# A change to a kernel

A Trainium2 kernel in Tile for eight cores. Each change is traced through the code before it is run; then its result is given, and at the end why.

## The inputs

From the reference program:

~~~python
D_MODEL = 1024
BATCH = 1
SEQ = 256
DEPTH = 2
CTX_LEN = 256
GRID_W = 64
HEAD_DIM = 64
ROPE_BASE = 10000.0
Q_BLOCK = 128
EPS = 1e-6
N_MOD = 9
N_BRANCH = 4
BRANCH_W = D_MODEL // 2
A_Q_HEADS = BRANCH_W // HEAD_DIM
A_KV_HEADS = 2
A_GROUP = A_Q_HEADS // A_KV_HEADS
B_CH = BRANCH_W
CONV_W = 31
C_HEADS = BRANCH_W // (2 * HEAD_DIM)
C_V_DIM = 2 * HEAD_DIM
D_GROUPS = 4
D_GROUP_CH = BRANCH_W // D_GROUPS
D_FF = 256 * ((8 * D_MODEL // 3 + 255) // 256)
ATTN_SCALE = HEAD_DIM ** -0.5
IN_SIZES = (A_Q_HEADS * HEAD_DIM, A_KV_HEADS * HEAD_DIM, A_KV_HEADS * HEAD_DIM,
            2 * B_CH,
            C_HEADS * 2 * HEAD_DIM, C_HEADS * 2 * HEAD_DIM, C_HEADS * C_V_DIM,
            D_GROUPS * D_GROUP_CH,
            N_BRANCH * D_MODEL)
IN_COLS = sum(IN_SIZES)
kernel_name = 'hybrid_prefix_dit_block'
_drawn_inputs = setup_float32
def setup_float32(seed: int = 0) -> dict:
    key = jax.random.key(0)
    ks = jax.random.split(key, 21)
    def nrm(k, shape, scale):
        return jax.random.normal(k, shape, jnp.float32) * scale
    return {
        'x': nrm(ks[0], (BATCH, SEQ, D_MODEL), 1.0),
        'c': nrm(ks[1], (BATCH, D_MODEL), 1.0),
        'ctx': nrm(ks[2], (BATCH, CTX_LEN, D_MODEL), 1.0),
        'c_ctx': nrm(ks[3], (D_MODEL,), 1.0),
        'ada_w': nrm(ks[4], (DEPTH, D_MODEL, N_MOD * D_MODEL), 0.5 * D_MODEL ** -0.5),
        'ada_b': nrm(ks[5], (DEPTH, N_MOD * D_MODEL), 0.01),
        'norm_g': 1.0 + nrm(ks[6], (DEPTH, 3, D_MODEL), 0.02),
        'ffn_w1': nrm(ks[7], (DEPTH, 2, D_MODEL, D_FF), D_MODEL ** -0.5),
        'ffn_w3': nrm(ks[8], (DEPTH, 2, D_MODEL, D_FF), D_MODEL ** -0.5),
        'ffn_w2': nrm(ks[9], (DEPTH, 2, D_FF, D_MODEL), D_FF ** -0.5),
        'w_in': nrm(ks[10], (DEPTH, D_MODEL, IN_COLS), D_MODEL ** -0.5),
        'qk_norm_a': 1.0 + nrm(ks[11], (DEPTH, 2, HEAD_DIM), 0.02),
        'conv_w': nrm(ks[12], (DEPTH, CONV_W, B_CH), CONV_W ** -0.5),
        'conv_b': nrm(ks[13], (DEPTH, B_CH), 0.01),
        'conv_ln_g': 1.0 + nrm(ks[14], (DEPTH, B_CH), 0.02),
        'conv_ln_b': nrm(ks[15], (DEPTH, B_CH), 0.01),
        'diff_lam': nrm(ks[16], (DEPTH, 4, HEAD_DIM), 0.1),
        'diff_subln_g': 1.0 + nrm(ks[17], (DEPTH, C_V_DIM), 0.02),
        'w_branch': nrm(ks[18], (DEPTH, N_BRANCH, BRANCH_W, D_MODEL), BRANCH_W ** -0.5),
        'w_out': nrm(ks[19], (DEPTH, D_MODEL, D_MODEL), D_MODEL ** -0.5),
        'final_g': 1.0 + nrm(ks[20], (D_MODEL,), 0.02),
    }
def setup_float32(seed=0):
    import zlib
    import numpy as np
    out = dict(_drawn_inputs(seed))
    spreads = {}
    factors = {'ada_b': 3.831,
     'norm_g': 6.366,
     'qk_norm_a': 8.0,
     'conv_b': 30.493,
     'conv_ln_g': 31.728,
     'conv_ln_b': 60.013,
     'diff_lam': 3.535,
     'diff_subln_g': 27.154,
     'final_g': 8.793}
    for name, (base, spread) in spreads.items():
        noise = np.random.default_rng([zlib.crc32(name.encode()), seed]).standard_normal(out[name].shape)
        drawn = base * np.exp(spread * noise) if base else spread * noise
        out[name] = jnp.asarray(drawn.astype(out[name].dtype))
    for name, factor in factors.items():
        out[name] = (out[name] * factor).astype(out[name].dtype)
    return out
def setup_inputs():
    return {k: jnp.asarray(v).astype(jnp.bfloat16) for k, v in setup_float32(0).items()}
~~~

## The kernel

This version passes the check below. Parts that the changes do not touch are left out, as marked.

~~~python
import math
import ml_dtypes
import numpy as np
import concourse.bass as bass
from concourse import mybir
from concourse.kernels.custom_comms import mesh
AF = mybir.ActivationFunctionType
OP = mybir.AluOpType
AX = mybir.AxisListType
BF = mybir.dt.bfloat16
F16 = mybir.dt.float16
F32 = mybir.dt.float32
I32 = mybir.dt.int32
SYNC = mybir.DependencyInfo(mybir.DependencyClass.Sync, mybir.DependencyReason.DATA)
RG = [list(range(8))]
EIGHT = ("core_a", "core_b", "hbm")
EPS = 1e-6
class _Event:
    def __init__(self):
        self.done, self.t = False, 0.0
    def set(self, t):
        self.done, self.t = True, t
class _Thread:
    def __init__(self, gen, prio, t):
        self.gen, self.prio, self.t = gen, prio, t
        self.need, self.end = None, _Event()
class _Order:
    BANKS = 7
    def __init__(self):
        self.free = {"P": 0.0, "A": 0.0, "V": 0.0, "G": 0.0}
        self.threads, self.cur = [], None
        self.banks = [0.0] * self.BANKS
    def spawn(self, gen, prio=None):
        th = _Thread(gen, self.cur.prio if prio is None else prio, self.cur.t if self.cur else 0.0)
        self._step(th)
        if not th.end.done:
            self.threads.append(th)
        return th.end
    def _step(self, th):
        old, self.cur = self.cur, th
        try:
            th.need = next(th.gen)
        except StopIteration:
            th.end.set(th.t)
        self.cur = old
    def cost(self, e, d, lat=0.08):
        th = self.cur
        st = max(th.t, self.free[e])
        self.free[e] = st + d
        th.t = st + d + (0.0 if e == "P" else lat)
    def fill(self, gap):
        n = int(min(gap, 4.0) / 0.27)
        for _ in range(n):
            self.keep_warm()
        self.free["P"] += 0.27 * n
    def run(self):
        while self.threads:
            best = None
            for th in self.threads:
                n = th.need
                if isinstance(n, _Event):
                    if not n.done:
                        continue
                    st = max(th.t, n.t)
                elif n == "bank":
                    if len(self.banks) <= (0 if th.prio < 3 else 2):
                        continue
                    st = max(th.t, min(self.banks))
                else:
                    st = max(th.t, self.free[n])
                k = (st + 0.02 * th.prio, th.prio)
                if best is None or k < best[0]:
                    best = (k, th, st)
            assert best is not None, [(t.prio, t.need) for t in self.threads]
            _, th, st = best
            if th.need == "P" and st - self.free["P"] > 0.8:
                self.fill(st - self.free["P"] - 0.4)
            if isinstance(th.need, _Event):
# ... lines 79 to 86 left out
    def __init__(self, order, key, eng, base, per):
        self.o, self.k, self.e, self.base, self.per = order, key, eng, base, per
    def __getattr__(self, name):
        fn = getattr(self.e, name)
        def call(*a, **kw):
            yield self.k
            fn(*a, **kw)
            n = max([int(np.prod(x.shape[1:])) for x in a if hasattr(x, "shape")])
            self.o.cost(self.k, self.base + self.per * n)
        return call
def input_shard_spec():
    return {
        "x": (None, EIGHT, None),
        "c": (None, EIGHT),
        "ctx": (None, EIGHT, None),
        "c_ctx": (EIGHT,),
        "ada_w": (None, EIGHT, None),
        "ffn_w1": (None, None, None, EIGHT),
        "ffn_w3": (None, None, None, EIGHT),
# ... lines 106 to 112 left out
def _tables():
    c16 = np.zeros((128, 4, 128), np.float16)
    c16[:, 0] = np.eye(128)
    c16[:, 1] = 1.0 / 1024
    for b in range(2):
        c16[b * 64:(b + 1) * 64, 2, b * 64:(b + 1) * 64] = 1.0 / 64
        for q in range(4):
            for j in range(16):
                m = b * 64 + q * 16 + j
                if q % 2 == 0:
                    c16[m + 16, 3, m] = -1.0
                else:
                    c16[m - 16, 3, m] = 1.0
    t = np.arange(256)
    row, col = (t // 64).astype(np.float32), (t % 64).astype(np.float32)
# ... lines 128 to 130 left out
    cs = np.stack([np.tile(np.cos(ang).T, (2, 1)), np.tile(np.sin(ang).T, (2, 1))], 1).astype(np.float32)
    i = np.arange(128)
    a = 2 * np.pi * (np.outer(i, i) % 128) / 128
    C, S = np.cos(a) / np.sqrt(128), np.sin(a) / np.sqrt(128)
# ... lines 135 to 140 left out
    dt_ = dt_.reshape(2, 2, 128, 256).transpose(2, 0, 1, 3)
    return c16, cs, dc.astype(np.float16), np.ascontiguousarray(dt_).astype(np.float16)
def kernel(tc, ins, outs):
    nc = tc.nc
    out = outs[0]
    pid = nc.partition_id()
    c16n, csn, dcn, dtn = _tables()
    c16_d = nc.inline_tensor(c16n, name="tab_c16")
    cs_d = nc.inline_tensor(csn, name="tab_cs")
    dc_d = nc.inline_tensor(dcn, name="tab_dc")
# ... lines 151 to 157 left out
    with es:
        cst = es.enter_context(tc.sbuf_pool(name="cst", bufs=1))
        wff = es.enter_context(tc.sbuf_pool(name="wff", bufs=2))
        wad = es.enter_context(tc.sbuf_pool(name="wad", bufs=2))
# ... lines 162 to 165 left out
        order = _Order()
        spawn, cost = order.spawn, order.cost
        V = _Eng(order, "V", nc.vector, 0.07, 0.00104)
        A = _Eng(order, "A", nc.scalar, 0.14, 0.00064)
        warm = pswarm.tile([128, 512], F32, name="warm")
        def keep_warm():
            nc.tensor.matmul(warm[:], ident, c16[:].rearrange("p a f -> p (a f)"), start=True, stop=True)
        order.keep_warm = keep_warm
        def bank():
            return psp.tile([128, 512], F32, name="ps")
        def ps():
            yield "bank"
            return bank()
        def rel(n=1):
            order.banks += [order.cur.t] * n
        def mm(o, lhsT, rhs, quarter=False, half=False, **kw):
            nc.tensor.matmul(o, lhsT, rhs, **kw)
            n = int(np.prod(rhs.shape[1:]))
            cost("P", max(n / 1950.0, 0.03) / (4 if quarter else 2 if half else 1))
        def wait(t):
            order.cur.t += t
            return
            yield
        dma = nc.sync.dma_start
        chain = []
        def wdma(out, in_, depth=2):
            i = nc.sync.dma_start(out=out, in_=in_)
            if len(chain) >= depth:
                tc.add_manual_dep(i.ins, chain[-depth].ins.name, SYNC, reason="weight pacing")
            chain.append(i)
        def bc(v):
            return v.unsqueeze(2).broadcast_to([128, 8, 32])
        def b3(ap):
            return ap.rearrange("p (c t) -> p c t", t=32)
        ccol = cst.tile([128, 2], BF, name="ccol")
        nc.gpsimd.dma_start(out=ccol[:, 0:1], in_=ins["c"].rearrange("o p -> p o"))
        nc.gpsimd.dma_start(out=ccol[:, 1:2], in_=ins["c_ctx"].rearrange("(p o) -> p o", o=1))
        xin = act.tile([64, 1024], BF, name="xin", tag="gt1", bufs=1)
        nc.scalar.dma_start(out=xin[0:32], in_=ins["x"][0])
        nc.scalar.dma_start(out=xin[32:64], in_=ins["ctx"][0])
        c16 = cst.tile([128, 4, 128], F16, name="c16")
        nc.scalar.dma_start(out=c16[:], in_=c16_d[:])
        ident, ones, blk, prot = (c16[:, i, :] for i in range(4))
        ada = {}
        def load_ada(l, j):
            t = wad.tile([128, 3072], BF, name="ada")
            for a in range(3):
                o = j * 3072 + a * 1024
                wdma(out=t[:, a * 1024:(a + 1) * 1024], in_=ins["ada_w"][l, :, o:o + 1024], depth=4 if not l and not j else 2)
            ada[l, j] = t
        load_ada(0, 0)
        pA = cst.tile([128, 128], BF, name="pA")
        pB = cst.tile([128, 128], BF, name="pB")
        nc.gpsimd.memset(pB[:], 0.0)
        dma(out=pA[0:72], in_=ins["ada_b"][0].rearrange("(r f) -> r f", f=128))
        dma(out=pA[72:120], in_=ins["norm_g"].rearrange("a b (r f) -> (a b r) f", f=128))
        dma(out=pA[120:128], in_=ins["final_g"].rearrange("(r f) -> r f", f=128))
        eps2 = cst.tile([2, 2, 256], BF, name="eps2")
        dma(out=eps2[:], in_=ep_d[:])
        ffw = {}
        small = []
        def one_small():
            if small:
                small.pop(0)()
        def load_ffn(l, i):
            w13 = wff.tile([128, 8, 2, 352], BF, name="w13")
            w2 = wff.tile([128, 3, 1024], BF, name="w2")
            s1 = ins["ffn_w1"][l, i].rearrange("(k p) f -> p k f", p=128)
            s3 = ins["ffn_w3"][l, i].rearrange("(k p) f -> p k f", p=128)
            for hk in range(2):
                ks = slice(hk * 4, hk * 4 + 4)
                wdma(out=w13[:, ks, 0, :], in_=s1[:, ks, :])
                wdma(out=w13[:, ks, 1, :], in_=s3[:, ks, :])
            s2 = ins["ffn_w2"][l, i]
            wdma(out=w2[:, 0:2, :], in_=s2[0:256].rearrange("(k p) f -> p k f", p=128))
            wdma(out=w2[0:96, 2, :], in_=s2[256:352])
            ffw[l, i] = (w13, w2)
        load_ffn(0, 0)
        def sm(**kw):
            small.append(lambda: dma(**kw))
        sm(out=pB[0:72], in_=ins["ada_b"][1].rearrange("(r f) -> r f", f=128))
        sm(out=pB[72:74], in_=ins["qk_norm_a"].rearrange("a b f -> a (b f)"))
        sm(out=pB[74:76], in_=ins["diff_subln_g"][:, :])
        for i, nm in enumerate(("conv_b", "conv_ln_g", "conv_ln_b")):
            sm(out=pB[76 + 2 * i:78 + 2 * i, 0:64], in_=ins[nm][:, :])
        for l in range(2):
            cw = ins["conv_w"][l]
            sm(out=pB[82 + 16 * l:97 + 16 * l, :].rearrange("j (o f) -> j o f", o=2),
               in_=cw[0:30].rearrange("(j o) f -> j o f", o=2))
            sm(out=pB[97 + 16 * l:98 + 16 * l, 0:64], in_=cw[30:31])
        dl = act.tile([128, 2, 4, 64], BF, name="dl", tag="gt0", bufs=1)
        sm(out=dl[:], in_=ins["diff_lam"].rearrange("a b f -> (a b f)").unsqueeze(0).broadcast_to([128, 512]).rearrange("p (a b f) -> p a b f", a=2, b=4))
        load_ada(0, 1)
        cs = cst.tile([128, 2, 256], F32, name="cs")
        sm(out=cs[:], in_=cs_d[:])
        csh = cst.tile([128, 2, 128], F32, name="csh")
        sm(out=csh[:], in_=cs_d[:, :, bass.ds((pid % 2) * 128, 128)])
        dct = cst.tile([128, 128], F16, name="dct")
        sm(out=dct[:], in_=dc_d[:, bass.ds(pid % 2, 1), :].rearrange("p a f -> p (a f)"))
        dtt = cst.tile([128, 2, 2, 256], F16, name="dtt")
        sm(out=dtt[:], in_=dt_d[:])
        cb = cst.tile([1, 2, 64], BF, name="cb")
        sm(out=cb[:], in_=ins["conv_b"].rearrange("(o l) f -> o l f", o=1))
        mixw = {}
        def load_mix(l):
            w = wmx.tile([128, 8, 1344], BF, name="win")
            s = ins["w_in"][l].rearrange("(k p) f -> p k f", p=128)
            o = 0
            def part(start, n):
                nonlocal o
                wdma(out=w[:, :, o:o + n], in_=s[:, :, bass.ds(start, n)])
                one_small()
                one_small()
                o += n
            part(pid * 64 + 768, 64)
            part(pid * 64 + 1280, 64)
            part((pid // 4) * 64 + 640, 64)
            part((pid // 2) * 128 + 2816, 128)
            part(pid * 64, 64)
            part((pid // 4) * 64 + 512, 64)
            part((pid // 2) * 128 + 1792, 128)
            part((pid // 2) * 128 + 2304, 128)
            part((pid // 2) * 128 + 3328, 128)
            for n in (1, 3, 0, 2):
                part(pid * 128 + 3840 + n * 1024, 128)
            wb = ins["w_branch"][l][:, :, bass.ds(pid * 128, 128)]
            aa = wmx.tile([128, 8, 128], BF, name="waa")
            bb = wmx.tile([128, 8, 128], BF, name="wbb")
            dd = wmx.tile([128, 8, 128], BF, name="wdd")
            cc = wmx.tile([128, 4, 128], BF, name="wcc")
            for t, n in ((bb, 1), (dd, 3), (aa, 0)):
                for h in range(2):
                    wdma(out=t[h * 64:h * 64 + 64], in_=wb[n].rearrange("(r p) f -> p r f", p=64))
            wdma(out=cc[:], in_=wb[2].rearrange("(r p) f -> p r f", p=128))
            wo = wmx.tile([128, 1024], BF, name="wo")
            wdma(out=wo[:], in_=ins["w_out"][l])
            mixw[l] = (w, aa, bb, cc, dd, wo)
        load_mix(0)
# ... lines 304 to 306 left out
        H = {s: cst.tile([128, 256], F32, name=f"h{s}") for s in (0, 1)}
        sil = cst.tile([128, 2], F32, name="silc")
        sc4 = cst.tile([128, 2, 2], F16, name="sc4")
        parT = cst.tile([128, 128], F32, name="parT")
        par2 = cst.tile([128, 128], F32, name="par2")
        GQ = cst.tile([128, 2], F32, name="gq")
        for s in (0, 1):
            yps[s] = cst.tile([128, 288], F16, name=f"yp{s}")
            nc.gpsimd.memset(yps[s][:], 0.0)
        def setup_a():
            yield from A.activation(sil[:], ccol[:], AF.Tanh, scale=0.5)
            yield from V.scalar_tensor_tensor(sil[:], sil[:], 1.0, ccol[:], OP.add, OP.mult)
            yield from V.tensor_scalar(sil[:], sil[:], 0.5, None, OP.mult)
            yield from V.tensor_copy(sc4[:, :, 0], sil[:])
            yield from V.tensor_tensor(sc4[:, :, 1], sil[:], sc4[:, :, 0], OP.subtract)
        def setup_x():
            p = yield from ps()
            yield "P"
            for k in range(8):
                mm(p[:, k * 64:(k + 1) * 64], xin[:, k * 128:(k + 1) * 128], ident[0:64, 0:64], start=True, stop=True)
            for s in (1, 0):
                yield from V.tensor_copy(b3(H[s][:]), p[:].rearrange("p (c t) -> p c t", t=64)[:, :, s * 32:s * 32 + 32])
# ... lines 329 to 335 left out
        def setup_b():
            p = yield from ps()
            yield "P"
            mm(p[:, 0:128], pB[:], ident, start=True, stop=True)
            yield from V.tensor_copy(par2[:], p[:, 0:128])
            rel()
            yield from V.tensor_scalar(GQ[:], par2[:, 72:74], 0.375, None, OP.mult)
        def lambdas(l):
            li = 0.8 - 0.6 * math.exp(-0.3 * l)
            pr = act.tile([128, 2, 64], F32, name="lpr", tag="t5h", bufs=6)
            dlv = dl[:, l].rearrange("p (a b) f -> p a b f", b=2)
            yield from V.tensor_tensor(pr[:], dlv[:, :, 0, :], dlv[:, :, 1, :], OP.mult)
            sm_ = act.tile([128, 2], F32, name="lsm")
            yield from V.tensor_reduce(sm_[:], pr[:], AX.X, OP.add)
            ex = act.tile([128, 2], F32, name="lex")
            yield from A.activation(ex[:], sm_[:], AF.Exp)
            lam = cst.tile([128, 1], F32, name=f"lam{l}")
# ... lines 353 to 355 left out
        def mix_consts(l):
            li = 0.8 - 0.6 * math.exp(-0.3 * l)
            sg = cst.tile([128, 1], F32, name=f"sg{l}")
            yield from V.tensor_scalar(sg[:], par2[:, 74 + l:75 + l], 1.0 - li, None, OP.mult)
            SG[l] = sg
            hg = cst.tile([64, 2], F32, name=f"hg{l}")
# ... lines 362 to 364 left out
            dg = act.tile([128, 16, 64], F16, name="dg", bufs=1)
            idt = act.tile([128, 64], F16, name="idt", bufs=1)
# ... lines 367 to 372 left out
        def mods(l, j):
# ... lines 374 to 379 left out
            mine = act.tile([128, 48], F32, name="mmine")
            yield from V.tensor_reduce(mine[:], p[:, 0:96].rearrange("p (f b) -> p f b", b=2), AX.X, OP.add)
            rel()
            ev = act.tile([128, 8, 48], F32, name="mev", bufs=1)
            mesh.tile_mesh_allgather_device(tc, ev[:], mine[:], "R p f -> S p R f", replica_groups=RG, stream="m")
            yield from wait(3.2 if (l, j) == (0, 0) else 5.5)
            red = act.tile([128, 3, 8, 2], F32, name="mred")
            yield from V.tensor_reduce(red[:].rearrange("p a b c -> p (a b c)"), ev[:].rearrange("p r f -> p f r"), AX.X, OP.add)
            bsrc = (parT if l == 0 else par2)[:, j * 24:(j + 1) * 24].rearrange("p (a b) -> p a b", b=8)
            m = cst.tile([128, 2, 3, 8], F32, name=f"mod{l}{j}")
            g = parT[:, 72 + (l * 3 + j) * 8:80 + (l * 3 + j) * 8]
            for s in (1, 0):
                yield from V.tensor_tensor(m[:, s], red[:, :, :, s], bsrc, OP.add)
                yield from V.scalar_tensor_tensor(m[:, s, 1, :], m[:, s, 1, :], 1.0, g, OP.add, OP.mult)
            yield from V.tensor_scalar(m[:, :, 2, :], m[:, :, 2, :], 0.5 if j == 1 else 0.25, None, OP.mult)
            MOD[l, j] = m
        def rsqrt(v, P, N, tag, bufs):
            y = act.tile([P, N], F32, name="rqa", tag=tag, bufs=bufs)
            yield from V.tensor_scalar(y[:].bitcast(I32), v.bitcast(I32), -0.5, 1597463007.0, OP.mult, OP.add)
            a = act.tile([P, N], F32, name="rqt", tag=tag, bufs=bufs)
            yield from V.tensor_tensor(a[:], y[:], y[:], OP.mult)
            yield from V.tensor_tensor(a[:], a[:], v, OP.mult)
            q = act.tile([P, N], F32, name="rqb", tag=tag, bufs=bufs)
            yield from V.scalar_tensor_tensor(q[:], a[:], -10.0 / 3, a[:], OP.add, OP.mult)
            yield from V.scalar_tensor_tensor(q[:], q[:], 5.0, y[:], OP.add, OP.mult)
            return q
        def rstd_of(h):
            sq = act.tile([128, 256], BF, name="nsq", tag="t5h", bufs=6)
            yield from A.activation(sq[:], h[:], AF.Square)
            p = yield from ps()
            yield "P"
            for k in range(8):
                mm(p[:, 0:32], ones, sq[:, k * 32:(k + 1) * 32], start=(k == 0), stop=False)
            mm(p[:, 0:32], eps2[:, 0, 0:128], eps2[:, 1, 0:32], start=False, stop=True)
            r = yield from rsqrt(p[:, 0:32], 128, 32, "rq32", 8)
            rel()
            return r
        def norm_ag(s, l, j):
            order.cur.prio = 0.2 * s if (l, j) != (0, 0) else 0.2 - 0.2 * s
            h = H[s]
            r = spawn(rstd_of_ev(h, rs_ := []))
            ha = act.tile([128, 256], F32, name="nha", tag="t1k", bufs=10)
            if (l, j) == (0, 0):
# ... lines 423 to 427 left out
                yield from V.tensor_tensor(b3(ha[:]), b3(ha[:]), bc(m[:, s, 1, :]), OP.mult)
            else:
                yield EV["mod", l, j]
                m = MOD[l, j]
# ... lines 432 to 435 left out
            n16 = act.tile([128, 256], F16, name="n16")
            yield from V.tensor_tensor(b3(n16[:]), b3(ha[:]), bc(m[:, s, 0, :]), OP.add)
            nt = act.tile([128, 8, 256], F16, name=f"nt{s}", bufs=1)
            mesh.tile_mesh_allgather_device(tc, nt[:], n16[:], "R p f -> S p R f", replica_groups=RG, stream=f"s{s}")
            NT[s] = nt[:].rearrange("p r (c t) -> p r c t", t=32)
            yield from wait(3.4)
            order.cur.prio = 1.2 if s == 0 else (1.0 if (l, j) in ((0, 0), (0, 1)) else 2.0)
        def rstd_of_ev(h, box):
            box.append((yield from rstd_of(h)))
        def half_add(s, send, i, p):
            rc = act.tile([128, 8, 128], F16, name=f"rc{s}", tag="ye", bufs=4)
            mesh.tile_mesh_alltoall_device(tc, rc[:], send[:], replica_groups=RG, stream=f"{'st'[i]}{s}")
            order.cur.prio = 0.2 * s
            yield from wait(2.6)
            yield "P"
            o = slice(i * 128, i * 128 + 128)
            for r in range(8):
                mm(p[:, o], ident, rc[:, r, :], start=(r == 0), stop=(r == 7))
            yield from V.tensor_tensor(H[s][:, o], H[s][:, o], p[:, o], OP.add)
        def evac1(send, p, d, s, l, j):
            o = send[:].rearrange("p s (c t) -> p c s t", t=32)[:, d % 4]
            i = p[:, (d % 2) * 256:(d % 2) * 256 + 256].rearrange("p (s t) -> p s t", t=32)
            g = MOD[l, j][:, s, 2, d:d + 1]
            if d % 2 == 0:
                yield from A.activation(o, i, AF.Copy, scale=g)
            else:
                yield from V.tensor_scalar(o, i, g, None, OP.mult)
        def evac2(send, p, d, s, l, j):
            e = spawn(evac1(send, p, d, s, l, j))
            yield from evac1(send, p, d + 1, s, l, j)
            yield e
            rel()
        def send_add(s, l, j, chunk, what):
            halves = []
            pr = []
            def finish(i, ends, send):
                for e in ends:
                    yield e
                if i:
                    EV[what, s, l, j // 2].set(order.cur.t)
                if not pr:
                    pr.append((yield from ps()))
                yield from half_add(s, send, i, pr[0])
            for i in range(2):
                send = act.tile([128, 8, 128], F16, name=f"sd{i}{s}", bufs=1)
                ends = []
                for jj in (2 * i, 2 * i + 1):
                    p = yield from ps()
                    yield "P"
                    for c in range(2):
                        chunk(p, c, 2 * jj + c)
                    ends.append(spawn(evac2(send, p, 2 * jj, s, l, j)))
                halves.append(spawn(finish(i, ends, send)))
            for e in halves:
                yield e
            rel()
        MS = (128, 128, 96)
        def ffn(s, l, i):
            yield EV["mod", l, 2 * i]
            w13, w2 = ffw[l, i]
            nt = NT[s]
            hh = act.tile([128, 3, 256], F16, name=f"hh{s}", bufs=1)
            def post(m, p):
                M = MS[m]
                st = act.tile([128, 256], F32, name="fsil", tag="t1k", bufs=10)
                yield from A.activation(st[0:M], p[0:M, 0:256], AF.Tanh, scale=0.5)
                yield from V.scalar_tensor_tensor(st[0:M], st[0:M], 1.0, p[0:M, 0:256], OP.add, OP.mult)
                yield from V.tensor_tensor(hh[0:M, m, :], st[0:M], p[0:M, 256:512], OP.mult)
                rel()
            ends = []
            for m in range(3):
                M = MS[m]
                p = yield from ps()
                for g in range(2):
                    yield "P"
                    for k in range(8):
                        mm(p[0:M, g * 256:(g + 1) * 256], w13[:, k, g, m * 128:m * 128 + M], nt[:, :, k, :],
                           start=(k == 0), stop=(k == 7))
                ends.append(spawn(post(m, p)))
            for e in ends:
                yield e
            def chunk(p, c, d):
                for m in range(3):
                    M = MS[m]
                    mm(p[:, c * 256:(c + 1) * 256], w2[0:M, m, d * 128:d * 128 + 128], hh[0:M, m, :],
                       start=(m == 0), stop=(m == 2))
            yield from send_add(s, l, 2 * i, chunk, "ffn")
        OA, OVA, OVC, OQA, OQC, OKC, OD, OG = 0, 128, 192, 320, 448, 576, 704, 832
        def conv_part(s, l, Y):
            w = mixw[l][0]
            nt = NT[s]
            p = yield from ps()
            yield "P"
            for k in range(8):
                mm(p[:, 0:256], w[:, k, OA:OA + 128], nt[:, :, k, :], start=(k == 0), stop=(k == 7))
            th = act.tile([64, 256], F32, name="cth", tag="t1k", bufs=10)
            yield from A.activation(th[:], p[64:128, 0:256], AF.Tanh, scale=0.5)
            yp = yps[s]
            yield from V.scalar_tensor_tensor(yp[0:64, 15:271], th[:], 1.0, p[0:64, 0:256], OP.add, OP.mult)
            rel()
            yield from A.copy(yp[64:128, 14:270], yp[0:64, 15:271])
            yield EV["const", l]
            p = yield from ps()
            yield "P"
            for t in range(2):
                o = p[:, t * 64:(t + 1) * 64]
                for j in range(16):
                    mm(o, yp[:, 2 * j + t * 128:2 * j + t * 128 + 128], DG[l][:, j, :], start=(j == 0), stop=False)
                mm(o, eps2[0:1, 1, 0:128], cb[0:1, l, :], start=False, stop=True)
            st = act.tile([128, 2, 2], F32, name="cst2", bufs=2)
            yc = act.tile([128, 128], F32, name="cyc", bufs=2)
            jk = act.tile([128, 64], F16, name="cjk", bufs=2)
            for t in range(2):
                yield from A.activation(jk[:], p[:, t * 64:(t + 1) * 64], AF.Square, accum_out=st[:, 1, t:t + 1])
            yield from V.tensor_reduce(st[:, 0, :], p[:, 0:128].rearrange("p (t f) -> p t f", t=2), AX.X, OP.add)
            ev = act.tile([128, 8, 4], F32, name="cev", bufs=2)
            mesh.tile_mesh_allgather_device(tc, ev[:], st[:].rearrange("p a t -> p (a t)"), "R p f -> S p R f", replica_groups=RG, stream="c")
            yield from A.copy(yc[:], p[:, 0:128])
            rel()
            yield from wait(2.6)
            s4 = act.tile([128, 2, 2], F32, name="cs4")
            yield from V.tensor_reduce(s4[:].rearrange("p a t -> p (a t)"), ev[:].rearrange("p r f -> p f r"), AX.X, OP.add)
            yield from V.tensor_scalar(s4[:], s4[:], 1.0 / 512, None, OP.mult)
            var = act.tile([128, 2], F32, name="cvar")
            yield from V.tensor_tensor(var[:], s4[:, 0, :], s4[:, 0, :], OP.mult)
            yield from V.tensor_tensor(var[:], s4[:, 1, :], var[:], OP.subtract)
            yield from V.tensor_scalar(var[:], var[:], 0.0, EPS, OP.max, OP.add)
            rs = yield from rsqrt(var[:], 128, 2, "rqc", 8)
            yield from V.tensor_scalar(rs[:], rs[:], 0.375, None, OP.mult)
            nm = act.tile([128, 2], F32, name="cnm")
            yield from V.scalar_tensor_tensor(nm[:], s4[:, 0, :], -1.0, rs[:], OP.mult, OP.mult)
            xn = act.tile([128, 2, 64], F16, name="cxn")
            for t in range(2):
                yield from A.activation(xn[:, t, :], yc[:, t * 64:(t + 1) * 64], AF.Identity, scale=rs[:, t:t + 1], bias=nm[:, t:t + 1])
            p = yield from ps()
            yield "P"
            for t in range(2):
                mm(p[0:64, t * 128:(t + 1) * 128], xn[:, t, :], ident, start=True, stop=True)
            th2 = act.tile([64, 256], F32, name="cth2", tag="t1k", bufs=10)
            u = act.tile([64, 256], F32, name="cu", tag="t1k", bufs=10)
            yield from A.activation(th2[:], p[0:64, 0:256], AF.Tanh, scale=hgb[l][:, 0:1], bias=hgb[l][:, 1:2])
            yield from V.tensor_scalar(u[:], p[0:64, 0:256], hgb[l][:, 0:1], hgb[l][:, 1:2], OP.mult, OP.add)
            rel()
            for a in range(2):
                ts = slice(a * 128, a * 128 + 128)
                yield from V.scalar_tensor_tensor(Y[0][a * 64:a * 64 + 64, 0:128], th2[:, ts], 1.0, u[:, ts], OP.add, OP.mult)
        def split(dst, src, lo):
            yield from A.copy(dst[0], src)
            if lo:
                yield from V.tensor_tensor(dst[1], src, dst[0], OP.subtract)
        def rope(src, n, cst_, lo, tag):
            hi = act.tile([128, n], F16, name="rhi" + tag, tag="t5h", bufs=6)
            p2 = yield from ps()
            yield from A.copy(hi[:], src)
            yield "P"
            mm(p2[:, 0:n], prot, hi[:], start=True, stop=not lo)
            if lo:
                lw = act.tile([128, n], F16, name="rlo" + tag, tag="t5h", bufs=6)
# ... lines 594 to 596 left out
            t1 = act.tile([128, n], F32, name="rt1" + tag, tag="t1k", bufs=10)
            t2 = act.tile([128, n], F32, name="rt2" + tag, tag="t1k", bufs=10)
# ... lines 599 to 602 left out
        def kv_tiles(l):
            if l not in KV:
                ka = act.tile([64, 512], F16, name="ka", bufs=1)
                kc = act.tile([128, 2, 512], F16, name="kc", bufs=1)
                v = act.tile([128, 4, 192], F16, name="v", bufs=1)
                KV[l] = (ka, kc, v)
            return KV[l]
        def values(s, l):
            w = mixw[l][0]
            nt = NT[s]
            _, _, v = kv_tiles(l)
            p = yield from ps()
            for t in range(2):
                yield "P"
                for k in range(8):
                    for q in range(4):
                        mm(p[q * 32:q * 32 + 32, t * 192:(t + 1) * 192], nt[:, t * 4 + q, k, :],
                           w[:, k, OVA:OVA + 192], quarter=True, start=(k == 0), stop=(k == 7), tile_position=(0, q * 32))
            yield from A.copy(v[:, 2 * s:2 * s + 2, :].rearrange("p a f -> p (a f)"), p[:, 0:384])
            rel()
        def gqa_qk(s, l, queries, box):
# ... lines 624 to 631 left out
            sq = act.tile([128, 256], BF, name="qsq", tag="t5h", bufs=6)
# ... lines 633 to 641 left out
            if queries:
                qa = act.tile([64, 256], F16, name=f"qa{s}", bufs=1)
                box["qa"] = qa
            if s == 0:
                qn = act.tile([128, 256], F32, name="qn", tag="t1k", bufs=10)
# ... lines 647 to 650 left out
                yield from V.tensor_tensor(qa[:], t1[0:64], t2[0:64], OP.add)
            else:
                yield from V.scalar_tensor_tensor(ka[:, so:so + 256], p[64:128, 0:256], gq[64:128], rs[64:128], OP.mult, OP.mult)
                if queries:
# ... lines 655 to 675 left out
        def diff_q(s, l, box):
            w = mixw[l][0]
            nt = NT[s]
            lo = l == 0
            qc = act.tile([128, 2, 128], F16, name=f"qc{s}", bufs=1)
            box["qc"] = qc
            p = yield from ps()
            yield "P"
            for k in range(8):
                mm(p[:, 0:128], w[:, k, OQC:OQC + 128], nt[:, bass.ds((pid % 2) * 4, 4), k, :],
                   start=(k == 0), stop=(k == 7))
            src = p[:, 0:128]
            if s == 0:
                t1, t2 = yield from rope(src, 128, csh, lo, "q")
                rel()
                yield from V.tensor_tensor(t1[:], t1[:], t2[:], OP.add)
                src = t1[:]
            yield from split((qc[:, 0, :], qc[:, 1, :]), src, lo)
            if s == 1:
                rel()
        def fourier(s, l, Y):
            w = mixw[l][0]
            nt = NT[s]
            p = yield from ps()
            yield "P"
            for k in range(8):
                mm(p[:, 0:256], w[:, k, OD:OD + 128], nt[:, :, k, :], start=(k == 0), stop=(k == 7))
            z = act.tile([128, 256], F16, name="dz", tag="t5h", bufs=6)
            yield from A.copy(z[:], p[:, 0:256])
            rel()
            p = yield from ps()
            yield "P"
            for t in range(2):
                mm(p[:, t * 128:(t + 1) * 128], z[:, t * 128:(t + 1) * 128], dct[:], start=True, stop=True)
            uv = act.tile([128, 2, 128], F16, name="duv", tag="t5h", bufs=6)
            yield from A.copy(uv[:].rearrange("p a f -> p (a f)"), p[:, 0:256])
            rel()
            p = yield from ps()
            yield "P"
            for half in range(2):
                n = 0
                for t in range(2):
                    for a in range(2):
                        mm(p[half * 64:half * 64 + 64, 0:128], uv[:, t, a * 64:(a + 1) * 64],
                           dtt[:, a, t, half * 128:half * 128 + 128], start=(n == 0), stop=(n == 3))
                        n += 1
            yield from A.copy(Y[0][:, 128:256], p[:, 0:128])
            rel()
        def gates(s, l, gt):
            w = mixw[l][0]
            nt = NT[s]
            for n in range(0, 4, 2):
                p = yield from ps()
                for a in range(2):
                    yield "P"
                    for k in range(8):
                        o = OG + (n + a) * 128
                        mm(p[:, a * 256:(a + 1) * 256], w[:, k, o:o + 128], nt[:, :, k, :], start=(k == 0), stop=(k == 7))
                yield from A.activation(gt[:, n:n + 2, :].rearrange("p a f -> p (a f)"), p[:], AF.Tanh, scale=0.5)
                rel()
        def softmax(p, nk):
            mx = act.tile([128, 1], F32, name="smx", bufs=6)
            yield from V.tensor_reduce(mx[:], p, AX.X, OP.max)
            yield from V.tensor_scalar(mx[:], mx[:], -0.125, None, OP.mult)
            e = act.tile([128, nk], F16, name=f"sme{nk}", bufs=4 if nk == 512 else 3)
            sm_ = act.tile([128, 1], F32, name="sms", bufs=6)
            yield from A.activation(e[:, 0:nk], p, AF.Exp, scale=0.125, bias=mx[:], accum_out=sm_[:])
            yield from V.reciprocal(sm_[:], sm_[:])
            return e, sm_
        def diag(sc, k=None):
            d = act.tile([128, 128], F16, name="sdg", bufs=6)
            yield from V.tensor_scalar(d[:], ident, sc, k, OP.mult, *([OP.mult] if k else []))
            return d
        def attend_c(s, l, box, Y):
            qc = box["qc"]
            _, kc, v = KV[l]
            k0 = 0 if s == 0 else 256
            nk = 512 - k0
            nt_ = nk // 128
            lo = l == 0
            got = {}
            def one(a):
                ap = slice(a * 64, a * 64 + 64)
                p = yield from ps()
                yield "P"
                terms = [(0, 0), (1, 0), (0, 1)] if lo else [(0, 0)]
                for i, (x, y) in enumerate(terms):
                    mm(p[:, 0:nk], qc[ap, x, :], kc[ap, y, k0:512], start=(i == 0), stop=(i == len(terms) - 1))
# ... lines 764 to 768 left out
                got[a] = e, (yield from diag(sm_[:]))
            x0 = spawn(one(0))
            yield from one(1)
            yield x0
            p = yield from ps()
            yield "P"
            for t in range(nt_):
                ts = slice(t * 128, t * 128 + 128)
                mm(p[:, ts], got[0][0][:, ts], got[0][1][:], start=True, stop=False)
                mm(p[:, ts], got[1][0][:, ts], got[1][1][:], start=False, stop=True)
            pt = act.tile([128, nk], F16, name=f"spt{s}", bufs=3)
# ... lines 780 to 785 left out
            sq = act.tile([128, 128], F32, name="osq", tag="t5h", bufs=6)
            ms = act.tile([128, 1], F32, name="oms")
            yield from A.activation(sq[:], p[:, 0:128], AF.Square, accum_out=ms[:])
            o16 = act.tile([128, 128], F16, name="o16")
# ... lines 790 to 799 left out
        def attend_a(s, l, box, Y, a):
            qa = box["qa"]
            ka, _, v = KV[l]
            k0 = 0 if s == 0 else 256
            nk = 512 - k0
            nt_ = nk // 128
# ... lines 806 to 813 left out
            for t in range(nt_):
                ts = slice(t * 128, t * 128 + 128)
                mm(p[:, ts], e[:, ts], d[:], start=True, stop=True)
            pt = act.tile([128, nk], F16, name=f"spt{s}", bufs=3)
# ... lines 818 to 826 left out
        def gather(s, Y, i):
            ye = act.tile([128, 8, 256], F16, name="ye", tag="ye", bufs=4)
            mesh.tile_mesh_allgather_device(tc, ye[:], Y[i][:], "R p f -> S p R f", replica_groups=RG, stream=f"{'es'[i]}{s}")
            yield from wait(3.2)
            return ye
        def packed(ps2, o, w, ye, c):
            for r in range(8):
                for a in range(2):
                    h = slice(a * 64, a * 64 + 64)
                    mm(ps2[a][:, o:o + 128], w[h, r, :], ye[h, r, c:c + 128], half=True, start=(r == 0), stop=(r == 7))
        def gate(g, gt, n, a, p):
            t = slice(a * 128, a * 128 + 128)
            yield from V.scalar_tensor_tensor(g[:, :, t], gt[:, n:n + 2, t], 1.0, p[:, 0:256].rearrange("p (n t) -> p n t", n=2), OP.add, OP.mult)
            rel()
        def early(s, l, Y, gt, ga, box):
            _, _, bb, _, dd, _ = mixw[l]
            ye = yield from gather(s, Y, 0)
            p = [(yield from ps()), (yield from ps())]
            yield "P"
            packed(p, 0, bb, ye, 0)
            packed(p, 128, dd, ye, 128)
            g = act.tile([128, 2, 256], F16, name="mge", bufs=2)
            yield ga
            for a in range(2):
                yield from gate(g, gt, 0, a, p[a])
            e = act.tile([128, 256], F16, name="mgs", bufs=2)
            yield from V.tensor_tensor(e[:], g[:, 0, :], g[:, 1, :], OP.add)
            box["early"] = e
        def merge(s, l, Y, gt, ev, box):
            _, aa, _, cc, _, wo = mixw[l]
            ye = yield from gather(s, Y, 1)
            g = act.tile([128, 2, 256], F16, name="mg", bufs=2)
            p = [(yield from ps()), (yield from ps())]
            yield "P"
            packed(p, 0, aa, ye, 0)
            ends = []
            for a in range(2):
                for h in range(4):
                    mm(p[a][:, 128:256], cc[:, h, :], ye[:, 2 * h + a, 128:256], start=(h == 0), stop=(h == 3))
                ends.append(spawn(gate(g, gt, 2, a, p[a])))
            for e in ends:
                yield e
            mg = act.tile([128, 256], F16, name="mgo")
            yield from V.tensor_tensor(g[:, 0, :], g[:, 0, :], g[:, 1, :], OP.add)
            yield ev
            yield from V.tensor_tensor(mg[:], g[:, 0, :], box["early"][:], OP.add)
            yield EV["mod", l, 1]
            def chunk(p, c, d):
                mm(p[:, c * 256:(c + 1) * 256], wo[:, d * 128:d * 128 + 128], mg[:], start=True, stop=True)
            yield from send_add(s, l, 1, chunk, "merge")
        def mix(s, l):
            Y = [act.tile([128, 256], F16, name=f"Y{i}{s}", bufs=1) for i in range(2)]
            gt = act.tile([128, 4, 256], F16, name=f"gt{s}", bufs=1)
            box = {}
            q = s == 0 or l == 0
            b = 3.5 if s else 1.5
            lead = 1
            parts = [spawn(gqa_qk(s, l, q, box), lead), spawn(diff_k(s, l), lead)]
            if q:
                parts.append(spawn(diff_q(s, l, box), lead + 0.5 * s))
            parts.append(spawn(values(s, l), lead))
            if q:
                cv = spawn(conv_part(s, l, Y), b + 1)
                fo = spawn(fourier(s, l, Y), b + 1)
                ga = spawn(gates(s, l, gt), b + 1.5)
                def after():
                    yield cv
                    yield fo
                    yield from early(s, l, Y, gt, ga, box)
                ea = spawn(after(), b + 1)
            for e in parts:
                yield e
            EV["kv", s, l].set(order.cur.t)
            if not q:
                return
            yield EV["kv", 1, l]
            at = [spawn(attend_c(s, l, box, Y), b)]
            at += [spawn(attend_a(s, l, box, Y, a), b) for a in range(2)]
            for e in at:
                yield e
            order.cur.prio = 1 + s
            yield from merge(s, l, Y, gt, ea, box)
        EV["x"] = _Event()
        for l in range(2):
            for j in range(3):
                EV["mod", l, j] = _Event()
            EV["const", l] = _Event()
            for s in (0, 1):
                EV["kv", s, l] = _Event()
                EV["merge", s, l, 0] = _Event()
                for i in range(2):
                    EV["ffn", s, l, i] = _Event()
        def final():
            h = H[0]
            ha = act.tile([128, 256], F32, name="nha", tag="t1k", bufs=10)
            r = spawn(rstd_of_ev(h, rs_ := []))
            yield from V.scalar_tensor_tensor(b3(ha[:]), b3(h[:]), 0.375, bc(parT[:, 120:128]), OP.mult, OP.mult)
            yield r
            n16 = act.tile([128, 256], F16, name="n16")
# ... lines 926 to 932 left out
            ob = act.tile([128, 256], BF, name="ob", tag="n16")
            yield from V.tensor_copy(ob[:], p[:, 0:256])
            rel()
            oe = act.tile([128, 8, 256], BF, name="oe", tag="ye", bufs=4)
            mesh.tile_mesh_allgather_device(tc, oe[:], ob[:], "R p f -> S p R f", replica_groups=RG, stream="s0")
            for q in range(4):
                (nc.sync if q % 2 == 0 else nc.scalar).dma_start(
                    out=out[0].rearrange("(r t) (q d) -> q t r d", t=32, q=4)[q], in_=oe[q * 32:q * 32 + 32])
        def stream(s):
            yield EV["x"]
            for l in range(2):
                yield from norm_ag(s, l, 0)
                yield from ffn(s, l, 0)
                yield from norm_ag(s, l, 1)
                yield from mix(s, l)
                if s and l:
                    return
                yield from norm_ag(s, l, 2)
                yield from ffn(s, l, 1)
            yield from final()
        def mod_thread():
            def go(l, j):
                yield from mods(l, j)
                EV["mod", l, j].set(order.cur.t)
            yield from wait(10.5)
            yield from go(0, 1)
            order.cur.prio = 3
# ... lines 960 to 967 left out
            load_ada(1, 0)
            yield from wait(16.0)
            yield from go(0, 2)
            load_ffn(1, 0)
            load_ada(1, 1)
            load_mix(1)
            yield EV["merge", 1, 0, 0]
            yield from go(1, 0)
            load_ada(1, 2)
            yield EV["ffn", 0, 0, 1]
            load_ffn(1, 1)
            yield from go(1, 1)
            yield EV["merge", 0, 0, 0]
            yield from mix_consts(1)
            EV["const", 1].set(order.cur.t)
            yield EV["ffn", 1, 1, 0]
            yield from go(1, 2)
        def start():
            yield from setup_a()
            spawn(setup_x())
            yield from mods(0, 0)
            EV["mod", 0, 0].set(order.cur.t)
            spawn(mod_thread(), 0)
        E = mybir.EngineType
        with tc.manual_schedule(engines={E.PE, E.DVE, E.Activation}):
            th = spawn(start(), 0)
            spawn(stream(1), 1)
            spawn(stream(0), 1.2)
            order.run()
            print('SIM', order.free)
        assert th.done
~~~

## The check

Each version is built for the chip and then run in the instruction-level simulator with its race detector on. The run must end, and the outputs must be finite and agree with the reference within bounds. A version can fail by a data race, a semaphore race, a deadlock, NaN or inf, wrong values, a read of memory that it has not written, or a refusal by the build. The simulator fills memory that was never written with NaN and refuses most reads of bytes that still belong to an earlier tile. Tile gives a tile its slot at its first write; tiles of one tag take their slots in the order in which the code first writes them, while other ready work may be reordered; a deadlock over slots is found when the kernel is built.

## Change 1, to the kernel above

~~~diff
--- before.py
+++ after.py
@@ -188,7 +188,7 @@
             yield
         dma = nc.sync.dma_start
         chain = []
-        def wdma(out, in_, depth=2):
+        def wdma(out, in_, depth=3):
             i = nc.sync.dma_start(out=out, in_=in_)
             if len(chain) >= depth:
                 tc.add_manual_dep(i.ins, chain[-depth].ins.name, SYNC, reason="weight pacing")
@@ -198,22 +198,25 @@
         def b3(ap):
             return ap.rearrange("p (c t) -> p c t", t=32)
         ccol = cst.tile([128, 2], BF, name="ccol")
-        nc.gpsimd.dma_start(out=ccol[:, 0:1], in_=ins["c"].rearrange("o p -> p o"))
-        nc.gpsimd.dma_start(out=ccol[:, 1:2], in_=ins["c_ctx"].rearrange("(p o) -> p o", o=1))
-        xin = act.tile([64, 1024], BF, name="xin", tag="gt1", bufs=1)
-        nc.scalar.dma_start(out=xin[0:32], in_=ins["x"][0])
-        nc.scalar.dma_start(out=xin[32:64], in_=ins["ctx"][0])
+        nc.scalar.dma_start(out=ccol[:, 0:1], in_=ins["c"].rearrange("o p -> p o"))
+        nc.scalar.dma_start(out=ccol[:, 1:2], in_=ins["c_ctx"].rearrange("(p o) -> p o", o=1))
+        seed = cst.tile([128, 1], F32, name="seed")
+        nc.vector.memset(seed[:], 0.0)
+        nc.scalar.activation(seed[:], seed[:], AF.Tanh)
         c16 = cst.tile([128, 4, 128], F16, name="c16")
-        nc.scalar.dma_start(out=c16[:], in_=c16_d[:])
         ident, ones, blk, prot = (c16[:, i, :] for i in range(4))
         ada = {}
         def load_ada(l, j):
             t = wad.tile([128, 3072], BF, name="ada")
             for a in range(3):
                 o = j * 3072 + a * 1024
-                wdma(out=t[:, a * 1024:(a + 1) * 1024], in_=ins["ada_w"][l, :, o:o + 1024], depth=4 if not l and not j else 2)
+                wdma(out=t[:, a * 1024:(a + 1) * 1024], in_=ins["ada_w"][l, :, o:o + 1024], depth=4 if not l and not j else 3)
             ada[l, j] = t
         load_ada(0, 0)
+        xin = act.tile([64, 1024], BF, name="xin", tag="gt1", bufs=1)
+        dma(out=xin[0:32], in_=ins["x"][0])
+        dma(out=xin[32:64], in_=ins["ctx"][0])
+        dma(out=c16[:], in_=c16_d[:])
         pA = cst.tile([128, 128], BF, name="pA")
         pB = cst.tile([128, 128], BF, name="pB")
         nc.gpsimd.memset(pB[:], 0.0)
@@ -232,12 +235,13 @@
             w2 = wff.tile([128, 3, 1024], BF, name="w2")
             s1 = ins["ffn_w1"][l, i].rearrange("(k p) f -> p k f", p=128)
             s3 = ins["ffn_w3"][l, i].rearrange("(k p) f -> p k f", p=128)
-            for hk in range(2):
-                ks = slice(hk * 4, hk * 4 + 4)
+            for hk in range(4):
+                ks = slice(hk * 2, hk * 2 + 2)
                 wdma(out=w13[:, ks, 0, :], in_=s1[:, ks, :])
                 wdma(out=w13[:, ks, 1, :], in_=s3[:, ks, :])
             s2 = ins["ffn_w2"][l, i]
-            wdma(out=w2[:, 0:2, :], in_=s2[0:256].rearrange("(k p) f -> p k f", p=128))
+            for m in range(2):
+                wdma(out=w2[:, m, :], in_=s2[m * 128:m * 128 + 128])
             wdma(out=w2[0:96, 2, :], in_=s2[256:352])
             ffw[l, i] = (w13, w2)
         load_ffn(0, 0)
@@ -273,7 +277,9 @@
             o = 0
             def part(start, n):
                 nonlocal o
-                wdma(out=w[:, :, o:o + n], in_=s[:, :, bass.ds(start, n)])
+                for k in range(0, 8, 512 // n):
+                    ks = slice(k, k + 512 // n)
+                    wdma(out=w[:, ks, o:o + n], in_=s[:, ks, bass.ds(start, n)])
                 one_small()
                 one_small()
                 o += n
@@ -552,7 +558,7 @@
             mesh.tile_mesh_allgather_device(tc, ev[:], st[:].rearrange("p a t -> p (a t)"), "R p f -> S p R f", replica_groups=RG, stream="c")
             yield from A.copy(yc[:], p[:, 0:128])
             rel()
-            yield from wait(2.6)
+            yield from wait(3.0)
             s4 = act.tile([128, 2, 2], F32, name="cs4")
             yield from V.tensor_reduce(s4[:].rearrange("p a t -> p (a t)"), ev[:].rearrange("p r f -> p f r"), AX.X, OP.add)
             yield from V.tensor_scalar(s4[:], s4[:], 1.0 / 512, None, OP.mult)
@@ -886,9 +892,9 @@
                 parts.append(spawn(diff_q(s, l, box), lead + 0.5 * s))
             parts.append(spawn(values(s, l), lead))
             if q:
-                cv = spawn(conv_part(s, l, Y), b + 1)
+                cv = spawn(conv_part(s, l, Y), 1.3 if s == 0 else b + 1)
                 fo = spawn(fourier(s, l, Y), b + 1)
-                ga = spawn(gates(s, l, gt), b + 1.5)
+                ga = spawn(gates(s, l, gt), b + 4)
                 def after():
                     yield cv
                     yield fo
~~~

### Trace

1. The hunks in order.
 - `wdma` depth 2 to 3: the pacing edges on `chain`.
 - `ccol` loads move from the gpsimd to the scalar queue. New `seed` [128,1] F32 in `cst`, with a vector memset and a scalar Tanh in place. `xin` and `c16` loads move to the sync queue behind `load_ada(0, 0)`. `load_ada` depth for later loads goes from 2 to 3.
 - `load_ffn`: `w13` in four k-pairs, `w2` rows 0:256 as two DMAs.
 - `load_mix.part`: each column block is split over k by `512 // n`.
 - `conv_part`: modelled wait 2.6 to 3.0.
 - `mix`: conv priority for s=0 goes from 2.5 to 1.3 (s=1 stays 4.5); gates priority goes from `b + 1.5` to `b + 4`, so 3.0 to 5.5 for s=0 and 5.0 to 7.5 for s=1.

2. Pacing. `if len(chain) >= depth: tc.add_manual_dep(i.ins, chain[-depth].ins.name, ...)`. The append follows the edge, so `chain[-3]` is the third previous DMA. The first three ada DMAs use depth 4 with chain lengths 0, 1, 2, so they get no edge. The first ffn DMA has length 3 and waits on ada piece 0; the next waits on piece 1. Later, each DMA n waits on n-3. Can an edge point forward and close a cycle? `chain` holds only DMAs already issued on the same sync queue, so every edge points backward. Does data safety depend on the pacing? Each of these DMAs writes its own slice, and consumers get waits by tile access tracking. Having more DMAs in flight changes pace only.

3. `ccol`. Sources `ins["c"]` (sharded to 128 columns) as [128,1] and `c_ctx` as [128,1], BF to BF. The Trainium skill ties accumulate and cast to the gpsimd path, and neither is used here, so the scalar queue is legal. The two writes hit columns 0 and 1. The readers are `A.activation(sil[:], ccol[:], ...)` and the `scalar_tensor_tensor` after it, both under the same name and later in the code. They get waits on both completions.

4. `seed`. `nc.vector.memset(seed[:], 0.0)` writes all 128 rows; `nc.scalar.activation(seed[:], seed[:], AF.Tanh)` reads them and writes back. It is a cross-engine read after write on one tile, which is tracked. Both are fp32 in SBUF, and Tanh is a function already used. Tanh of 0 is finite, and nothing reads `seed` afterwards. The growth is a few bytes per partition before padding, so no sum is needed. Both instructions come before `tc.manual_schedule`, ahead of the hand-ordered streams, with no reader to wait for. Closed.

5. `xin` and `c16`. `c16` is now sliced into `ident, ones, blk, prot` before its DMA is issued. Slicing makes access patterns and reads nothing. Is there a read before the DMA in code order? Between the two stand only `load_ada(0, 0)`'s DMAs and the `xin` DMAs. `keep_warm` and `mm` first run in `order.run` or `spawn(start(), 0)`, far below. `xin` still covers rows 0:32 and 32:64, and `setup_x` reads all 64. Slot order: tag `gt1` gets `xin` first and the stream-1 `gt1` tile in `mix` later; the order of first writes is unchanged.

6. `load_ffn`. `for hk in range(4)` with `ks` = 0:2, 2:4, 4:6, 6:8 covers k 0..7 for both g. `w2[:, m, :]` takes `s2[0:128]` and `s2[128:256]`; row p of block k was `s2[k*128 + p]` under the old rearrange, so the layout is the same. Rows 256:352 go to the 96 partitions as before. No element is left unwritten: `chunk` reads `w2[0:M, m, ...]` with M = 128, 128, 96.

7. `part`. For n=64, `512 // 64` = 8 and `range(0, 8, 8)` gives one DMA of k 0:8. For n=128 the step is 4: k 0:4 and 4:8. Every `part` call uses 64 or 128. The column sum is 64×3 + 128 + 64×2 + 128×3 + 128×4 = 1344, the width of `win`. `o += n` stays outside the k loop. The two `one_small()` calls per part also stay outside it: 13 parts still pop up to 26, so each small load is issued at the same part. The list is 3+3+4+1 = 11 loads, then cs, csh, dct, dtt, cb = 16, so all are popped in `load_mix(0)`.

8. The wait of 3.0. `wait` only adds to `order.cur.t`, which is a modelled time; the real wait for the allgather's data comes from `ev` being read. It moves the emission order alone.

9. Bank gate. `if len(self.banks) <= (0 if th.prio < 3 else 2): continue`. Gates had 3.0 and 5.0, both already in the class that needs three free banks, and 5.5 and 7.5 are in it too. Conv for s=0 was 2.5 and is 1.3, both under 3. So no thread changes class. Can `early` hold banks while waiting for gates? It takes two banks, then `yield ga`. If both streams' `early` hold two, 7 - 4 = 3 remain, and 3 > 2 admits gates once the other holders release. Conv at `yield EV["const", l]` holds nothing, because `rel()` precedes it. No new holding pattern arises.

10. Emission order of `gt`. `merge` spawns `gate(g, gt, 2, a, p[a])` without an explicit wait on `ga`; the explicit wait is only in `early`, and `yield ev` stands after the gates of `merge`. Could the read of `gt[:, 2:4]` be emitted before gates writes it, now that gates is less urgent? Dependencies follow emission, so that would be a read of unwritten bytes. The key is `st + 0.02 * th.prio`, so 2.5 more priority costs 0.05 us in the key. Gates has a small `th.t`, so its `st` is the PE's free time: it takes any PE slot where no other thread is ready within about 0.1 us. It needs four 8-matmul groups of 256 columns, about 8×0.131 = 1.05 us each.

11. Against that stands the time before `merge` reaches its gates: the `kv` event of stream 1, the attention threads with their softmax chains on A and V, then `yield from wait(3.2)` in `gather`, then two banks. Gates also waits for three free banks, as before. The PE would have to be saturated by other threads through all of this for the order to flip. `run`, `attend_a` and `one` are partly left out, so the exact order cannot be formed. The suspicion remains possible but unlikely, since the shift is 0.05 us.

12. Slots under the new order. Conv for s=0 may emit earlier. `cth`, `cth2` and `cu` use `t1k` with 10 slots; each is written and then read within a few steps, and none is held across an event. `cst2`, `cyc`, `cev` and `cjk` have 2 bufs, one per stream. The `gt0` slot starts with `dl`, whose readers are in `lambdas`; later gates only gives those readers more time. A `t1k` inversion would need ten live tiles at once. The visible live set includes the rope pairs, `qn`, conv tiles, `fsil` and `nha`, which can come near ten.

13. Weighing. Every new DMA split covers its bytes, the moved loads precede their readers, and the pacing edges only point backward. The riskiest access is `gate`'s read of `gt[:, 2:4]` in `merge`, closed in practice by `yield from wait(3.2)` in `gather` and the attention before it. The remaining doubt is the reordering of emission (a read too early, or a slot cycle). The forecast is a pass.

Verdict before the run: it passes the check (chance of passing: 80 in 100).

### Result

The version read memory that it had not written, or went out of bounds.

~~~text
concourse.bass_interp.WorkerFailure: Worker process crashed during simulation: 1 (exit code 1), 2 (exit code 1), 3 (exit code 1), 4 (exit code 1), 5 (exit code 1), 7 (exit code 1), 8 (exit code 1)
Worker 1 raised RuntimeError: Attempt to read data for sbuf tensor gt1_654 (id: 81) accessed memory that's potentially conflicting with
- xin_134 (line 216, id: 10)
(The other workers' errors are in this exception's `raised`, and on stderr.)
~~~

## Trying a fix

Step 10 found this fault and step 11 dismissed it. `gt1_654` (id 81) is stream 1's `gt`, read by `merge` ahead of the `gates` write; its bytes still belong to `xin_134` (line 216, id 10), the earlier tile of tag `gt1`. The repair must order `merge` after `ga`.

~~~diff
--- before.py
+++ after.py
@@ -911,4 +911,5 @@
             for e in at:
                 yield e
+            yield ga
             order.cur.prio = 1 + s
             yield from merge(s, l, Y, gt, ea, box)
~~~

With `yield ga` before `merge`, both activations that write `gt` are emitted before any gate reads it. The wait holds neither a bank nor a `ye` slot of `merge`. Both `early` threads may hold two banks each, which leaves three of seven, and `gates` needs more than two. The risk is a changed emission order that closes a slot cycle, or a second fault hidden behind this read. The missing edge is plain, so a pass is likelier. Chance of passing: 80 in 100.

The patched version passed the check.

The run confirms that the read of `gt1` ahead of its write is gone and that no slot cycle or second fault shows; the patched version was not run on a chip. The patch cures the fault but adds more order than needed: `gather` and the `aa` matmuls, which read no `gt`, now also come after `ga`. Every line of change 1 stays.

## Why change 1 failed

Tile builds dependencies in the order in which the Python generators issue instructions, so a read issued before its write gets no wait on it. Before change 1, only the usual order of issue protected `merge`'s read of `gt[:, 2:4]`; no event did.

A chip would be harmed: with no dependency from write to read, the gate would multiply by whatever bytes lie there. That is not run.

The trace in hindsight. Steps 10 and 11 found the exact read and then dismissed it: "possible but unlikely, since the shift is 0.05 us". Step 10 argued as though `gates` needs only a free PE slot; step 11 did name the three free banks but passed over them with "as before". In the printed code a thread at priority 3 or more that asks for a bank is skipped while `len(self.banks) <= 2`. Stream 1's attention, at 3.5, is under the same limit, but its `merge`, at `1 + s` = 2, takes banks under the looser one. So step 11's claim that the PE would have to be saturated for the order to flip is false: a shortage of banks can also hold `gates` back. The priority key also breaks near-ties on every PE step, so 0.05 us per choice can repeat over many choices. Which of the two effects flipped the order, the runs do not show. Nor do they separate the lower priority of `gates` from the new conv priority and the modelled wait of 3.0, which also move the order of issue.

Step 13's "closed in practice by `yield from wait(3.2)`" treats a modelled delay as an ordering, though step 8 had said that `wait` only adds to `order.cur.t`. The patched version puts an event in its place.

Step 9 holds in that no thread changes its bank class. Step 10's figures hold too: 32 matmuls at 256/1950 are about 4.2 us in all, or 1.05 us for each of its four groups. Step 2's "waits on ada piece 0" is right.

To carry over. When a change can move the order of issue in a generator-ordered schedule, list each read of a tile that another generator writes, and see that an event, directly or through other events, or a spawn of the reader after the write puts the write first; a modelled delay or usual order is not a wait.
